# A change to a kernel

A Trainium2 kernel in Tile. Each change is traced through the code before it is run; then its result is given, and at the end why.

## The inputs

From the reference program:

~~~python
D_MODEL = 2048
BATCH = 1
SEQ = 256
DEPTH = 2
CHUNK = 64
N_MIXERS = 4
EPS = 1e-6
N_MOD = 6
CONV_WIDTH = 31
GLA_HEADS = 4
GLA_DK = D_MODEL // (2 * GLA_HEADS)
GLA_DV = D_MODEL // GLA_HEADS
GLA_GATE_RANK = 16
GLA_GATE_TEMP = 16.0
RET_HEADS = 8
RET_DK = D_MODEL // RET_HEADS
RET_DV = 2 * RET_DK
ROPE_BASE = 10000.0
SGU_CHUNK = 128
SGU_HEADS = 8
SGU_WIDTH = 2 * D_MODEL
SGU_HEAD_DIM = SGU_WIDTH // SGU_HEADS
FFN_HIDDEN = 5632
FFN_CONV_WIDTH = 3
GLA_IN = 2 * GLA_HEADS * GLA_DK + 2 * GLA_HEADS * GLA_DV + GLA_GATE_RANK
RET_IN = 2 * RET_HEADS * RET_DK + 2 * RET_HEADS * RET_DV
kernel_name = 'hybrid_streaming_encoder_interleaved'
_drawn_inputs = setup_inputs
def setup_inputs(seed: int = 0) -> dict:
    key = jax.random.key(seed)
    ks = iter(jax.random.split(key, 32))
    f32 = jnp.float32
    def nrm(shape, scale):
        return jax.random.normal(next(ks), shape, f32) * scale
    D, F = D_MODEL, FFN_HIDDEN
    nA, nB, nC, nD = (_n_uses(m) for m in range(N_MIXERS))
    return {
        'x': nrm((BATCH, SEQ, D), 1.0),
        'c': nrm((BATCH, D), 1.0),
        'ada_w': nrm((DEPTH, D, N_MOD * D), 0.5 * D ** -0.5),
        'ada_b': nrm((DEPTH, N_MOD * D), 0.02),
        'norm_g': 1.0 + nrm((DEPTH, 4, D), 0.05),
        'ffn_w_in': nrm((DEPTH, D, 2 * F), D ** -0.5),
        'ffn_conv_w': nrm((DEPTH, FFN_CONV_WIDTH, F), FFN_CONV_WIDTH ** -0.5),
        'ffn_conv_b': nrm((DEPTH, F), 0.02),
        'ffn_w_out': nrm((DEPTH, F, D), F ** -0.5),
        'cm_w_in': nrm((nA, D, 2 * D), D ** -0.5),
        'cm_dw_w': nrm((nA, CONV_WIDTH, D), CONV_WIDTH ** -0.5),
        'cm_dw_b': nrm((nA, D), 0.02),
        'cm_ln_g': 1.0 + nrm((nA, D), 0.05),
        'cm_ln_b': nrm((nA, D), 0.05),
        'cm_w_out': nrm((nA, D, D), D ** -0.5),
        'gla_w_in': nrm((nB, D, GLA_IN), D ** -0.5),
        'gla_w_gate': nrm((nB, GLA_GATE_RANK, GLA_HEADS * GLA_DK), GLA_GATE_RANK ** -0.5),
        'gla_b_gate': nrm((nB, GLA_HEADS * GLA_DK), 0.1),
        'gla_norm_g': 1.0 + nrm((nB, GLA_DV), 0.05),
        'gla_w_out': nrm((nB, GLA_HEADS * GLA_DV, D), (GLA_HEADS * GLA_DV) ** -0.5),
        'ret_w_in': nrm((nC, D, RET_IN), D ** -0.5),
        'ret_w_out': nrm((nC, RET_HEADS * RET_DV, D), (RET_HEADS * RET_DV) ** -0.5),
        'sgu_w_in': nrm((nD, D, 2 * SGU_WIDTH), D ** -0.5),
        'sgu_ln_g': 1.0 + nrm((nD, SGU_WIDTH), 0.05),
        'sgu_ln_b': nrm((nD, SGU_WIDTH), 0.05),
        'sgu_w_s': nrm((nD, SGU_HEADS, SGU_CHUNK, SGU_CHUNK), SGU_CHUNK ** -0.5),
        'sgu_b_s': 1.0 + nrm((nD, SGU_HEADS, SGU_CHUNK), 0.1),
        'sgu_w_out': nrm((nD, SGU_WIDTH, D), SGU_WIDTH ** -0.5),
    }
def setup_inputs(seed=0):
    import zlib
    import numpy as np
    out = dict(_drawn_inputs(seed))
    spreads = {}
    factors = {'ffn_conv_b': 7.492,
     'cm_dw_b': 3.849,
     'cm_ln_g': 2.767,
     'cm_ln_b': 2.882,
     'gla_b_gate': 4.272,
     'gla_norm_g': 4.15}
    for name, (base, spread) in spreads.items():
        noise = np.random.default_rng([zlib.crc32(name.encode()), seed]).standard_normal(out[name].shape)
        drawn = base * np.exp(spread * noise) if base else spread * noise
        out[name] = __import__('jax').numpy.asarray(drawn.astype(out[name].dtype))
    for name, factor in factors.items():
        out[name] = (out[name] * factor).astype(out[name].dtype)
    return out
~~~

## The kernel

This version passes the check below. Parts that the changes do not touch are left out, as marked.

~~~python
from contextlib import ExitStack
import concourse.bass as bass
import concourse.tile as tile
from concourse import mybir
from concourse._compat import with_exitstack
F32 = mybir.dt.float32
F32R = mybir.dt.float32r
BF16 = mybir.dt.bfloat16
AF = mybir.ActivationFunctionType
ALU = mybir.AluOpType
P = 128
D = 2048
KT = D // P
T = 256
FH = 5632
NF = FH // P
CW = 31
FW = 3
CH = 64
# ... lines 20 to 30 stand in the diff
        "qk0 v0 decays0 factors0 "
        "qk1 v1 decays1 scores0 factors1 "
        "qk2 outputs0 v2 gate00 gate10 norm0 decays2 gated0 scores1 factors2 "
        "qk3 outputs1 v3 gate01 gate11 norm1 decays3 gated1 scores2 factors3 "
# ... lines 35 to 42 stand in the diff
C_DWB = C_AB + 2 * 6 * KT
C_LNG = C_DWB + KT
C_LNB = C_LNG + KT
C_FW = C_LNB + KT
C_FB = C_FW + 2 * FW * NF
C_BG = C_FB + 2 * NF
C_GN = C_BG + 8
NPAR = C_GN + 4
class Stream:
    def __init__(self, tc, ctx, items, ada_row, ada_col, raw_bufs=4, split_bufs=4):
# ... lines 53 to 57 left out
        self.raw = ctx.enter_context(tc.tile_pool(name="raw", bufs=raw_bufs))
        self.parts = ctx.enter_context(tc.tile_pool(name="parts", bufs=split_bufs))
        self.cols = None
        self.ahead = raw_bufs
        self.loaded = 0
        self.done = 0
        self.pos = 0
        self.raws = {}
        self.tiles = {}
        self.late = []
        self.spare = {}
        self.sums = []
        self.hold = None
        self.first = SPLIT_FIRST
        self.index = {it["key"]: i for i, it in enumerate(items)}
    def load(self, upto):
        while self.loaded < min(upto, len(self.items)):
            it = self.items[self.loaded]
            pool = self.cols if it["early"] else self.raw
# ... lines 77 to 80 left out
    def _process(self, i):
# ... lines 82 to 84 left out
        r = self.raws.pop(i)
        if it["kind"] != "w":
            self.late.append((it, r))
# ... lines 88 to 90 left out
        for s in range(0, it["n"], w):
            if it["key"] in self.spare:
                pool, tag = self.spare[it["key"]][:2]
                hi, lo = (pool.tile([P, w], F32R, tag=tag, name=f"{a}{i}_{s}") for a in ("hi", "lo"))
            else:
                hi = self.parts.tile([P, w], F32R, tag="hi", name=f"hi{i}_{s}")
                lo = self.parts.tile([P, w], F32R, tag="lo", name=f"lo{i}_{s}")
            with self.tc.high_priority(self.first):
                a, v = self.hold[0 if s == 0 else 1] if self.hold else (None, None)
                with self.tc.issue_after(a.ins) if a else ExitStack():
                    nc.scalar.copy(hi[:, :w], r[:, s : s + w])
                with self.tc.issue_after(v.ins) if v else ExitStack():
# ... lines 103 to 105 left out
        self.tiles[i] = (his, los, w)
# ... lines 107 to 131 left out
        for _ in range(n):
# ... lines 133 to 144 left out
class Later(list):
    def __init__(self, make):
        self.make = make
    def need(self, k):
        while len(self) <= min(k, KT - 1):
            self.extend(self.make(len(self)))
@with_exitstack
def trunk_kernel(ctx: ExitStack, tc: tile.TileContext, x, cvec, ccol, adar, adac, adah, par, taps, wgate,
                 cin, cout, gin, gv, gout, fin, fout, out):
    nc = tc.nc
    V, A, G = nc.vector, nc.scalar, nc.gpsimd
    PS = bass.MemoryType.PSUM
    const = ctx.enter_context(tc.tile_pool(name="const", bufs=1))
    hpool = ctx.enter_context(tc.tile_pool(name="hpool", bufs=16))
    ypool = ctx.enter_context(tc.tile_pool(name="ypool", bufs=8))
    dram = ctx.enter_context(tc.tile_pool(name="dram", bufs=2, space=bass.MemoryType.DRAM))
    small = ctx.enter_context(tc.tile_pool(name="small", bufs=2))
    psum1 = ctx.enter_context(tc.tile_pool(name="psum1", bufs=1, space=PS))
# ... lines 163 to 165 left out
    A.dma_start(out=pr[:, :C_DWB], in_=par[:, :C_DWB])
    ones = const.tile([P, P], F32, tag="ones", name="ones")
    G.memset(ones, 1.0)
    epsb = const.tile([P, 1], F32, tag="epsb", name="epsb")
    G.memset(epsb, EPS)
    onec = const.tile([P, 1], F32, tag="onec", name="onec")
    G.memset(onec, 1.0)
    cz = const.tile([P, KT, 32], F32, tag="cz", name="cz")
    G.memset(cz, 0.0)
    table = const.tile([P, 1], F32, tag="table", name="table")
    A.activation(table, onec, AF.Silu)
    A.activation(cz[:, :, 0], cc, AF.Silu)
    cb = const.tile([P, D], F32, tag="cb", name="cb")
    ident = const.tile([P, P], F32, tag="ident", name="ident")
    G.memset(ident, 1.0)
    G.affine_select(out=ident, in_=ident, pattern=[[-1, P]], compare_op=ALU.is_equal, fill=0.0, base=0, channel_multiplier=1)
    mask32 = const.tile([P, 32], F32, tag="mask32", name="mask32")
    V.tensor_add(mask32, ident[:, :32], ident[:, 32:64])
    V.tensor_add(mask32, mask32, ident[:, 64:96])
    V.tensor_add(mask32, mask32, ident[:, 96:])
    X = [[const.tile([P, 512], F32, tag=f"x{t}{c}", name=f"x{t}{c}") for c in range(4)] for t in range(2)]
    mod = {(l, m): const.tile([P, KT], F32, tag=f"m{l}{m}", name=f"m{l}{m}") for l in range(2) for m in range(6)}
    def pc(c, n=1):
        return pr[:, c : c + n]
    items = []
    def item(kind, key, src, n=D):
        early = key[0] == "col" or key[:2] == ("row", 0) and key[2] != 5
        items.append(dict(kind=kind, key=key, src=src, n=n, early=early))
    def wblk(key, src, n=2048):
        item("w", key, src, n)
    rows, cols = [], []
    def fill(n):
        for l, m, k in rows[:n]:
            item("row", ("row", l, m, k), adar[l, m * KT + k])
        del rows[:n]
    def fillc(n):
        for l, m, k, nk, i in cols[:n]:
            item("col", ("col", l, m, k, nk, i), adac[m, k // 4, i] if nk == 4 else adah[1 - m, k // 2, i])
        del cols[:n]
    def ada_step(s):
# ... lines 206 to 212 stand in the diff
        if kind == "col":
            cols.insert(0, (0, m, k0, nk, i))
            fillc(1)
# ... lines 216 to 223 stand in the diff
    n = 0
    for s, (k0, nk, j0, j1) in enumerate(STEPS):
        for i in range((j1 - j0) * nk // 8):
            wblk(("cin", s, i), cin[n])
            n += 1
            for a in range(ADA[s][i]):
                if ada and (s < 2 or s == 3 or s == 2 and a == 0):
                    put(ada.pop(0))
                else:
                    fill(1)
    assert not ada
    gap_cols = list(cols[:4])
    fillc(4)
# ... lines 237 to 244 stand in the diff
    def ffn_items(l):
        for g, (p0, np_) in enumerate(GROUPS):
            for j in range(p0, p0 + np_):
                wblk(("fa", l, j), fin[l, j])
                wblk(("fb", l, j), fin[l, NF + j])
                fill(j > 2)
            for c in range(4):
                for i in range(np_ // 4):
                    wblk(("fo", l, g, c, i), fout[l, p0 // 4 + i, c])
                    fill(g < len(GROUPS) - 1 or c < 3)
    rows += [(0, 5, k) for k in range(KT)]
    rows += [(1, m, k) for k in range(KT) for m in (1, 0)]
    rows += [(1, m, k) for m in (2, 3) for k in range(KT)]
    ffn_items(0)
    rows += [(1, 4, k) for k in range(KT)]
# ... lines 260 to 282 left out
    assert not rows
    rows += [(1, 5, k) for k in range(KT)]
    ffn_items(1)
    assert not rows
    def ada_row(key, r):
        _, l, m, k = key
        with tc.issue_after(apool["ln"].ins) if "ln" in apool and l == 0 else ExitStack():
            V.tensor_tensor_reduce(out=r, in0=r, in1=cb, scale=1.0, scalar=0.0, op0=ALU.mult, op1=ALU.add,
                                   accum_out=mod[l, m][:, k : k + 1])
    def ada_col(key, r):
        _, l, m, k0, nk, i = key
        n = nk * P
        if i == 0:
            apool["t"] = psum1.tile([P, 512], F32, tag="ada", name=f"ada{l}{m}{k0}")[:, :n]
        ps = apool["t"]
        per = D // n
        for j in range(per):
            kt = per * i + j
            with tc.issue_after(apool["tok"].ins) if "tok" in apool else ExitStack():
                nc.tensor.matmul(ps[32 * (j % 4) : 32 * (j % 4) + 32], cz[:, kt], r[:, j * n : (j + 1) * n],
                                 start=kt < 4, stop=kt >= KT - 4, tile_position=(0, 32 * (j % 4)))
        if i == KT // per - 1:
# ... lines 305 to 318 stand in the diff
    apool = {}
    st = Stream(tc, ctx, items, ada_row, ada_col)
    early = ExitStack()
    st.cols = early.enter_context(tc.tile_pool(name="cols", bufs=4))
    for t in range(2):
        st.load(t + 2)
        for c in range(4):
            nc.sync.dma_start(out=X[t][c], in_=x[t, :, c * 512 : (c + 1) * 512])
    st.load(5)
    nc.sync.dma_start(out=cb, in_=cvec.to_broadcast([P, D]))
    nc.sync.dma_start(out=pr[:, C_DWB:], in_=par[:, C_DWB:])
    pp = {"ps": ctx.enter_context(tc.tile_pool(name="psum", bufs=6, space=PS))}
    def mm_blocks(keys, act, nk=KT):
        parts = [st.get(key, 1 if key is keys[-1] else 0) for key in keys]
        pss = [pp["ps"].tile([P, 2 * T], F32, tag="ps", name="ps_" + "_".join(map(str, key))) for key in keys]
        run = 2 if isinstance(act, Later) and len(act) < nk else RUN
        for k0 in range(0, nk, run):
            if isinstance(act, Later):
                act.need(k0 + run + 2)
            for ps, (hi, lo) in zip(pss, parts):
                for k in range(k0, k0 + run):
                    nc.tensor.matmul(ps, hi(k * P), act[k], start=k == 0, stop=False)
                for k in range(k0, k0 + run):
                    nc.tensor.matmul(ps[:, :T], lo(k * P), act[k][:, :T], start=False, stop=k == nk - 1)
        return pss
    def mm_block(key, act, nk=KT):
        return mm_blocks([key], act, nk)[0]
    def evac(ps, dst):
        t = small.tile([P, T], F32, tag="t", name="t", bufs=3)[: ps.shape[0]]
        A.copy(t, ps[:, T:])
        V.tensor_add(dst, ps[:, :T], t)
    def split(src, dst):
        A.copy(dst[:, :T], src)
        V.tensor_sub(dst[:, T:], src, dst[:, :T].bitcast(F32))
    def token_squares(src, ss, t, c):
        junk = small.tile([P, 512], BF16, tag="sq", name="junk", bufs=3)
        return A.activation(junk, src, AF.Square, accum_out=ss[t][:, c : c + 1])
    def new_sums(name):
        return [small.tile([P, 4], F32, tag=f"ss{t}", name=f"ss{name}{t}") for t in range(2)]
    def token_rstd(ss, name):
        r = small.tile([P, 1], F32, tag="tr", name="tr" + name)
        V.tensor_reduce(r, ss, mybir.AxisListType.X, ALU.add)
        A.activation(r, r, AF.Sqrt, bias=epsb, scale=1.0 / D)
        V.reciprocal(r, r)
        return r
    def warm(func, src):
        d = small.tile([P, 1], F32, tag="warm", name="warm")
        A.activation(d, src[:, :1], func, scale=0.0, bias=onec)
    def rstd_of(acc, n, name):
        r = small.tile([P, T], F32, tag="rstd", name=name, bufs=1)
        A.activation(r, acc, AF.Sqrt, bias=epsb, scale=1.0 / n)
        V.reciprocal(r, r)
        return r
    def add_bias(l, m):
        ks = [k for k in range(KT) if ("row", l, m, k) in st.index]
        a, n = ks[0], len(ks)
        for k in range(0, KT, 4):
            if k not in ks:
                st.upto(("col", l, m, k, 4, 3))
        st.upto(("row", l, m, a + n - 1))
        V.tensor_add(mod[l, m][:, a : a + n], mod[l, m][:, a : a + n], pc(C_AB + l * 96 + m * KT + a, n))
    def scale_gain(l, which, sc, a=0, n=KT):
        g = pc(C_NG + l * 64 + which * KT + a, n)
        V.scalar_tensor_tensor(mod[l, sc][:, a : a + n], mod[l, sc][:, a : a + n], 1.0, g, ALU.add, ALU.mult)
    def token_diag(ss, name):
        r = token_rstd(ss, name)
        dg = small.tile([P, P], F32, tag="dgx", name="dgx" + name, bufs=2)
        apool["dg"] = V.tensor_scalar_mul(dg, ident, r)
        return dg
    def h_tiles(l, which, sh, sc, dg, ks):
        hs = []
        for k0 in ks[::2]:
            ps = pp["ps"].tile([P, 2, T], F32, tag="ps", name=f"ps_h{l}{which}_{k0}")
            for k in (k0, k0 + 1):
                for t in range(2):
                    nc.tensor.matmul(ps[:, k - k0, t * P : (t + 1) * P], X[t][k // 4][:, (k % 4) * P : (k % 4 + 1) * P],
                                     dg[t], start=True, stop=True)
            for k in (k0, k0 + 1):
                n = ps[:, k - k0]
# ... lines 398 to 408 stand in the diff
    def pre_norm(l, which, sh, sc, dg):
        add_bias(l, sh)
        add_bias(l, sc)
        scale_gain(l, which, sc)
        st.prepare(1, 0)
        st.hold = (None, apool["x"]), (apool["sq"], apool["dg"])
        st.prepare(2, 0)
        st.hold = None
        return Later(lambda k: h_tiles(l, which, sh, sc, dg, range(k, k + 2)))
    def gate_rows(l, which, gate, room=None):
        add_bias(l, gate)
        V.tensor_mul(mod[l, gate], mod[l, gate], pc(C_NG + l * 64 + which * KT, KT))
        row = dram.tile([KT, P], F32, tag="row", name=f"row{l}{which}")
        with nc.allow_non_contiguous_dma("2048 numbers"):
            G.dma_start(out=row.rearrange("k p -> p k"), in_=mod[l, gate])
        gs = []
        for c in range(4):
            g = room[c].rearrange("p (a b) -> p a b", b=P) if room else hpool.tile([P, 4, P], F32, tag="h", name=f"g{l}{which}{c}")
            G.dma_start(out=g, in_=row[4 * c : 4 * c + 4].unsqueeze(0).to_broadcast([P, 4, P]))
            gs.append(g.rearrange("p a b -> p (a b)"))
        return gs
    def token_products(pv, t, parts, act, kt, nk):
# ... lines 431 to 434 left out
        nc.tensor.matmul(pv, ah, wh, start=kt == 0, stop=False)
        nc.tensor.matmul(pv, ah, wl, start=False, stop=False)
        apool["tok"] = nc.tensor.matmul(pv, al, wh, start=False, stop=kt == nk - 1)
    def mm_tokens(key, act, nk, each, last=False):
        pv = [pp["ps"].tile([P, 512], F32, tag="ps", name="ps_" + "_".join(map(str, key)) + f"_{t}") for t in range(2)]
        if last:
            n = nk // 4
            parts = [st.get(key + (i,), 0 if i == n - 1 else 1) for i in range(n)]
            for t in range(2):
                for kt in range(nk):
                    token_products(pv[t], t, parts[kt // 4], act, kt, nk)
                each(t, pv[t])
            return
        for i in range(nk // 4):
            parts = st.get(key + (i,), 1)
            for kk in range(4):
                for t in range(2):
                    token_products(pv[t], t, parts, act, 4 * i + kk, nk)
        for t in range(2):
            each(t, pv[t])
    def keep_clock(src, tag="ada"):
        pool = psum1 if tag == "ada" else pp["ps"]
        ps = pool.tile([P, 512], F32, tag=tag, name="clock")
        nc.tensor.matmul(ps[:, : src.shape[-1]], ident, src, start=True, stop=True)
    def post_norm(l, which, t, ss, ys, last=False):
        if t and not last:
            for c in range(2):
                keep_clock(ys[t, c])
# ... lines 463 to 476 stand in the diff
        ss = new_sums(f"y{l}{which}")
        ys, dg, gs = {}, {}, []
        for c in range(4):
            def each(t, pv):
# ... lines 481 to 488 stand in the diff
                if c == 3:
                    dg[t] = post_norm(l, which, t, ss, ys)
            mm_tokens((name, c), act, KT, each, c == 3)
        return dg
    def conv_mixer(l):
# ... lines 494 to 500 stand in the diff
                    token_squares(X[t][c], ss, t, c)
            dg = [token_diag(ss[t], f"in{t}") for t in range(2)]
# ... lines 503 to 542 stand in the diff
                    Y[j] = pool.tile([P, 2, T], F32, tag=tag, name=f"pair{j}")
                    A.copy(Y[j], ps)
                    return
                V.tensor_add(Y[j], Y[j], ps)
# ... lines 547 to 574 stand in the diff
            A.activation(cb, cb, AF.Silu)
# ... lines 576 to 582 stand in the diff
                        st.flush()
                        st.finish()
                        after = step_tiles(s + 1)
                    for j in range(j0 + per * i, j0 + per * i + per):
                        ps = pp["ps"].tile([P, 2, T], F32, tag="ps", name=f"ps_cin{s}_{j}")
                        for b in range(2):
                            for k in range(nk):
                                o = ((j % per * 2 + b) * nk + k) * P
                                ah, al = hs[k][:, :T], hs[k][:, T:]
                                nc.tensor.matmul(ps[:, b], hi(o), ah, start=k == 0, stop=False)
                                nc.tensor.matmul(ps[:, b], hi(o), al, start=False, stop=False)
# ... lines 594 to 612 stand in the diff
            r = small.tile([P, T], F32, tag="rstd", name="r_ln", bufs=1)
            us = []
            line = []
            def queue(f, *args):
                with tc.issue_after(line[-1].ins) if line else ExitStack():
                    line.append(f(*args))
            def center(j):
                if j < KT:
                    queue(V.tensor_sub, zs[j], zs[j], mu)
            def low(j):
                if j >= 0:
                    queue(V.tensor_sub, us[j][:, T:], zs[j], us[j][:, :T].bitcast(F32))
            with tc.high_priority(SPLIT_FIRST):
                queue(V.scalar_tensor_tensor, part_a, acc["m"], 1.0 / D, part_a, ALU.mult, ALU.add)
                queue(V.tensor_add, mu, mean_a, part_a)
                A.activation(part_a, part_a, AF.Square)
                queue(V.scalar_tensor_tensor, r, acc["v"], 1.0 / D, part_a, ALU.mult, ALU.subtract)
                queue(V.tensor_scalar_max, r, r, 0.0)
                A.activation(r, r, AF.Sqrt, bias=epsb)
                warm(AF.Silu, r)
# ... lines 633 to 638 stand in the diff
                    us.append(hpool.tile([P, 2 * T], F32R, tag="h", name=f"uc{j}"))
                    A.copy(us[j][:, :T], zs[j])
                    low(j - 2)
                    center(j + 3)
                low(KT - 2)
# ... lines 644 to 650 stand in the diff
            st.ahead = 4
        pp["u"] = ctx.enter_context(tc.tile_pool(name="upool", bufs=16))
        return dg
    def ffn(l, dg, last):
        hs = pre_norm(l, 2, 3, 4, dg)
        ss = new_sums(f"y{l}3")
        ys, dg = {}, {}
        with tc.tile_pool(name="ff", bufs=2) as ff:
            for g, (p0, np_) in enumerate(GROUPS):
                us = []
                for j in range(p0, p0 + np_):
# ... lines 662 to 669 left out
                    A.activation(cv, a, AF.Identity, bias=pc(C_FB + l * NF + j), scale=pc(c0 + 2))
                    V.scalar_tensor_tensor(cv[:, 1:], a[:, : T - 1], pc(c0 + 1), cv[:, 1:], ALU.mult, ALU.add)
                    V.scalar_tensor_tensor(cv[:, 2:], a[:, : T - 2], pc(c0), cv[:, 2:], ALU.mult, ALU.add)
                    A.activation(cv, cv, AF.Silu)
# ... lines 674 to 678 left out
                    u = pp["u"].tile([P, 2 * T], F32R, tag="u", name=f"u{l}_{j}")
                    split(b, u)
                    us.append(u)
                if g == len(GROUPS) - 1:
                    gs = gate_rows(l, 3, 5)
                    st.spare["fo", l, g, 3, 1] = hpool, "h", 512
                for c in range(4):
                    def each(t, pv):
                        if g == 0:
                            ys[t, c] = ypool.tile([P, 512], F32, tag="y", name=f"yf{l}_{t}{c}")
                            A.copy(ys[t, c], pv)
                            return
                        V.tensor_add(ys[t, c], ys[t, c], pv)
                        if g == len(GROUPS) - 1:
# ... lines 693 to 699 stand in the diff
                    mm_tokens(("fo", l, g, c), us, np_, each, end)
        return dg
    def gla_mixer(l, dg):
        hs = pre_norm(l, 0, 0, 1, dg)
        with tc.tile_pool(name="gl", bufs=1) as gl:
            mask = gl.tile([P, P], F32, tag="mask", name="mask")
            G.memset(mask, 1.0)
            G.affine_select(out=mask, in_=mask, pattern=[[-1, P]], compare_op=ALU.is_gt, fill=0.0, base=0, channel_multiplier=1)
            G.memset(mask[CH:, :CH], 0.0)
            ps, q00 = mm_blocks([("g",), ("q", 0, 0)], hs)
# ... lines 710 to 712 left out
            q, k, v, r, of, squares, us = {}, {}, {}, {}, {}, {}, []
            def queries_keys(h):
                qt = ypool.tile([P, 2 * T], F32, tag="y", name=f"q{h}")
                kt = ypool.tile([P, 2 * T], F32, tag="y", name=f"k{h}")
                for b in range(2):
                    ps = q00 if h == b == 0 else mm_block(("q", h, b), hs)
                    q[h, b] = qt[:, b * T : (b + 1) * T]
                    t = small.tile([P, T], F32, tag="t", name="t", bufs=3)
                    A.activation(t, ps[:, T:], AF.Copy, scale=1.0 / 16)
                    V.scalar_tensor_tensor(q[h, b], ps[:, :T], 1.0 / 16, t, ALU.mult, ALU.add)
# ... lines 723 to 726 left out
            def values(h):
                def each(t, pv):
                    v[h, t] = ypool.tile([P, 512], F32, tag="y", name=f"v{h}{t}")
                    A.copy(v[h, t], pv)
                mm_tokens(("v", h), hs, KT, each)
            def after(key):
                return tc.issue_after(apool[key].ins) if key in apool else ExitStack()
            def decays(h):
                gw = free[:16, T:]
                nc.sync.dma_start(out=gw, in_=wgate[:, h * T : (h + 1) * T])
                zs, es, bls = [], [], []
                for b in range(2):
                    n = f"{h}{b}"
                    ps = pp["ps"].tile([P, 2 * T], F32, tag="ps", name="pz" + n)
                    nc.tensor.matmul(ps[:, :T], gw[:, b * P : (b + 1) * P], glow, start=True, stop=True)
                    z = gl.tile([P, T], F32, tag=f"z{b}", name="z" + n, bufs=2)
                    A.activation(z, ps[:, :T], AF.Identity, bias=pc(C_BG + 2 * h + b))
                    e = gl.tile([P, T], F32, tag=f"ep{b}", name="ep" + n, bufs=2)
                    V.scalar_tensor_tensor(e, z, -1.0, z, ALU.mult, ALU.min)
                    zs.append(z)
                    es.append(e)
                with after("silu"):
                    for e in es:
                        A.activation(e, e, AF.Exp)
                    for e in es:
                        apool["exp"] = A.activation(e, e, AF.Ln, bias=onec)
                for b in range(2):
                    z, e = zs[b], es[b]
                    V.scalar_tensor_tensor(z, z, 0.0, e, ALU.min, ALU.subtract)
                    for c in range(0, T, CH):
                        V.tensor_tensor_scan(z[:, c : c + CH], ones[:, :CH], z[:, c : c + CH], 0.0, ALU.mult, ALU.add)
                    bl = gl.tile([P, 4], F32, tag=f"bl{b}", name=f"bl{h}{b}", bufs=2)
# ... lines 759 to 768 left out
                    ex = small.tile([P, T], F32, tag="sq", name="ex" + n, bufs=3)
# ... lines 770 to 791 left out
                pf = pp["ps"].tile([P, 512], F32, tag="ps", name=f"pf{h}")
                pb = pp["ps"].tile([P, 512], F32, tag="ps", name=f"pb{h}")
# ... lines 794 to 809 left out
                S = gl.tile([P, T + P], F32, tag="S", name=f"S{h}")
# ... lines 811 to 816 left out
            def outputs(h, S):
                for i in range(4):
                    o = i * P
                    po = pp["ps"].tile([P, 512], F32, tag="ps", name=f"po{h}{i}")
# ... lines 821 to 825 left out
                    sq = small.tile([P, T], F32, tag="sq", name=f"sqo{h}{i}", bufs=3)
# ... lines 827 to 832 left out
            def norm(h):
                acc = psum1.tile([P, T], F32, tag="acc", name=f"acco{h}")
# ... lines 835 to 844 left out
            def gated(h, i):
                V.tensor_mul(r[h, i], r[h, i], of[h, i])
                u = pp["u"].tile([P, 2 * T], F32R, tag="u", name=f"o{h}{i}")
                split(r[h, i], u)
                us.append(u)
            parts = {}
            for step, h in GLA_ORDER:
                if step == "qk":
                    queries_keys(h)
                elif step == "v":
                    values(h)
                elif step == "decays":
                    parts[h] = decays(h)
                elif step == "factors":
                    parts[h] = factors(h, *parts[h])
                elif step == "scores":
                    parts[h] = scores(h, *parts[h])
                elif step == "outputs":
                    outputs(h, parts.pop(h))
                elif step == "norm":
                    norm(h)
                elif step == "gate0":
                    gate(h, 0)
                elif step == "gate1":
# ... lines 869 to 875 left out
        with tc.tile_pool(name="go", bufs=8) as go:
            st.spare["gout", 3, 1] = hpool, "h", 512
            st.spare["gout", 3, 2] = go, "go", 512
# ... lines 879 to 883 left out
_DRAM = [
    ("x", (2, P, D)), ("cvec", (1, D)), ("ccol", (P, KT)),
    ("adar", (2, 96, P, D)), ("adac", (6, 4, 4, P, D)), ("adah", (2, 2, 2, P, D)), ("par", (P, NPAR)), ("taps", (P, KT * 32)), ("wgate", (16, 1024)),
    ("cin", (32, P, D)), ("cout", (4, 4, P, D)), ("gin", (33, P, D)), ("gv", (4, 4, P, D)), ("gout", (4, 4, P, D)),
    ("fin", (2, 2 * NF, P, D)), ("fout", (2, FH // 512, 4, P, D)),
]
def program():
    import concourse.bacc as _bacc
    nc = _bacc.Bacc("TRN2", target_bir_lowering=False, num_devices=1)
    args = [nc.dram_tensor(f"in_{n}", s, F32, kind="ExternalInput").ap() for n, s in _DRAM]
    args.append(nc.dram_tensor("out_0_dram", (2, P, D), F32, kind="ExternalOutput").ap())
    with tile.TileContext(nc) as tc:
        trunk_kernel(tc, *args)
    return nc
def layout(inp):
    import numpy as np
    g = {k: np.asarray(v) for k, v in inp.items() if not k.startswith(("ret_", "sgu_"))}
    def cols(a):
        return a.reshape(-1, P).T
    def blocks(w):
        k, n = w.shape
        return w.reshape(k // P, P, n // P, P).transpose(2, 1, 0, 3).reshape(n // P, P, k)
# ... lines 906 to 913 stand in the diff
        fw, cols(g["ffn_conv_b"]), cols(g["gla_b_gate"]), cols(g["gla_norm_g"]),
    ], axis=1)
    gw = g["gla_w_in"][0]
    ci = blocks(g["cm_w_in"][0])
    ci = np.stack([ci[:KT], ci[KT:]], axis=1).reshape(KT, 2, P, KT, P)
    ci = [ci[j0:j1, :, :, k0 : k0 + nk].reshape(-1, 8 // nk, 2, P, nk, P).transpose(0, 3, 1, 2, 4, 5).reshape(-1, P, D)
          for k0, nk, j0, j1 in STEPS]
    ah = g["ada_w"][0].reshape(2, 8, P, 6, 8, T)[:, :, :, 1::-1, :2].transpose(3, 4, 0, 2, 1, 5)
    wr = np.concatenate([gw[:, :2048], gw[:, 4096:6160], np.zeros((D, 112), gw.dtype)], axis=1)
    res = dict(
        x=g["x"].reshape(2, P, D), cvec=g["c"], ccol=g["c"].reshape(KT, P).T,
        adar=g["ada_w"].transpose(0, 2, 1).reshape(2, 96, P, D),
        adac=g["ada_w"][0].reshape(4, 4, P, 6, 4, 512).transpose(3, 4, 0, 2, 1, 5).reshape(6, 4, 4, P, D), adah=ah, par=par, taps=late, wgate=g["gla_w_gate"][0],
        cin=np.concatenate(ci), cout=tokblocks(g["cm_w_out"][0]), gin=blocks(wr), gv=tokblocks(gw[:, 2048:4096]), gout=tokblocks(g["gla_w_out"][0]),
        fin=np.stack([blocks(w) for w in g["ffn_w_in"]]), fout=np.stack([tokblocks(w) for w in g["ffn_w_out"]]),
    )
    return {f"in_{n}": np.ascontiguousarray(res[n]).reshape(s) for n, s in _DRAM}
def kernel(**inputs):
    import numpy as np
# ... lines 933 to 935 left out
    return np.asarray(r.results[0]["out_0_dram"]).reshape(1, T, D)
~~~

## The check

Each version is built for the chip and then run in the instruction-level simulator with its race detector on. The run must end, and the outputs must be finite and agree with the reference within bounds. A version can fail by a data race, a semaphore race, a deadlock, NaN or inf, wrong values, a read of memory that it has not written, or a refusal by the build. The simulator fills memory that was never written with NaN and refuses most reads of bytes that still belong to an earlier tile. Tile gives a tile its slot at its first write; tiles of one tag take their slots in the order in which the code first writes them, while other ready work may be reordered; a deadlock over slots is found when the kernel is built.

## Change 1, to the kernel above

~~~diff
--- before.py
+++ after.py
@@ -20,11 +20,11 @@
 EPS = 1e-6
 SPLIT_FIRST = 200
 RUN = 8
-LAG = 2
-NA = 10
+LAG = 1
+NA = 12
 STEPS = ((0, 2, 0, 16), (2, 2, 0, 16), (4, 4, 0, 16), (8, 4, 0, 8), (12, 4, 0, 8), (8, 8, 8, 16))
-ADA = ((2, 1, 1, 0), (3, 3, 2, 0), (1, 1, 2, 1, 2, 1, 2, 1), (3, 3, 2, 0), (2, 3, 3, 2), (2, 2, 2, 2, 2, 1, 1, 0))
-COLS = {2: (0, 4), 4: (8, 16)}
+ADA = ((2, 1, 1, 0), (3, 3, 2, 0), (1, 1, 2, 1, 2, 1, 2, 1), (3, 3, 2, 0), (3, 3, 3, 3), (2,) * 8)
+COLS = {4: (12, 16)}
 GLA_ORDER = [
     (w[:-1], int(w[-1]))
     for w in (
@@ -35,8 +35,7 @@
         "gate02 outputs2 gate12 norm2 gated2 scores3 gate03 outputs3 gate13 norm3 gated3"
     ).split()
 ]
-COLS_COUT = (0, 0, 0, 0), (1, 1, 1, 1), (1, 1, 1, 1), (0, 0, 0, 0)
-ROWS_COUT = (0, 0, 0, 1), (1, 1, 2, 1), (2, 1, 1, 1), (0, 0, 0, 0)
+ROWS_COUT = (1, 1, 1, 1), (1, 1, 1, 1), (1, 2, 1, 1), (0, 0, 0, 0)
 GROUPS = ((0, 16), (16, 16), (32, 12))
 C_NG = 0
 C_AB = C_NG + 2 * 4 * KT
@@ -206,7 +205,7 @@
         nk = STEPS[s][1]
         if nk == 2:
             return [(s, "col", m, i) for m in (1, 0) for i in range(2)]
-        return [e for i in range(4) for e in ((s, "col", 1, i), (s, "row", 0, i))]
+        return [e for i in range(4) for e in ((s, "col" if s == 2 else "row", 1, i), (s, "row", 0, i))]
     def put(e):
         s, kind, m, i = e
         k0, nk = STEPS[s][:2]
@@ -216,8 +215,8 @@
         else:
             rows.insert(0, (0, m, k0 + i))
             fill(1)
-    cols += [(0, m, k, 4, i) for m in (2, 4) for k in range(*COLS[m], 4) for i in range(4)]
-    rows += [(0, m, k) for m in (2, 3, 4) for k in range(KT) if m == 3 or not COLS[m][0] <= k < COLS[m][1]]
+    cols += [(0, m, k, 4, i) for m in COLS for k in range(*COLS[m], 4) for i in range(4)]
+    rows += [(0, m, k) for m in (2, 3, 4) for k in range(KT) if m not in COLS or not COLS[m][0] <= k < COLS[m][1]]
     for e in ada_step(0):
         put(e)
     ada = [e for s in range(1, 5) for e in ada_step(s)]
@@ -237,8 +236,6 @@
     for c in range(4):
         for i in range(4):
             wblk(("cout", c, i), cout[i, c])
-            n = COLS_COUT[c][i]
-            fillc(n)
             fill(ROWS_COUT[c][i])
     assert not cols
     assert not rows
@@ -305,14 +302,16 @@
             trs = []
             for h in range(0, n, T):
                 tr = small.tile([P, T], F32, tag="sq", name=f"adat{l}{m}{k0}{h}", bufs=3)
-                V.transpose(out=tr, in_=ps[:, h : h + T])
+                with tc.issue_after(apool["r"].ins) if "r" in apool else ExitStack(), tc.high_priority(SPLIT_FIRST):
+                    V.transpose(out=tr, in_=ps[:, h : h + T])
                 trs.append(tr.rearrange("p (c a i) -> p c a i", a=4, i=32))
             def sums():
                 pt = apool["sums"](f"adas{l}{m}{k0}")
                 for c, tr in enumerate(trs):
                     for a in range(4):
-                        nc.tensor.matmul(pt[32 * a : 32 * a + 32, 2 * c : 2 * c + 2], mask32, tr[:, :, a, 0],
-                                         start=True, stop=True, tile_position=(0, 32 * a))
+                        with tc.issue_after(apool["tok"].ins) if "tok" in apool else ExitStack():
+                            nc.tensor.matmul(pt[32 * a : 32 * a + 32, 2 * c : 2 * c + 2], mask32, tr[:, :, a, 0],
+                                             start=True, stop=True, tile_position=(0, 32 * a))
                 with tc.high_priority(SPLIT_FIRST):
                     V.tensor_add(mod[l, m][:, k0 : k0 + nk], pt[:, :nk], pc(C_AB + l * 96 + m * KT + k0, nk))
             st.sums.append(sums)
@@ -398,11 +397,8 @@
                 h = hpool.tile([P, 2 * T], F32R, tag="h", name=f"h{l}{which}_{k}")
                 f = small.tile([P, T], F32, tag="t", name="hn", bufs=3)
                 a1, s1 = mod[l, sc][:, k : k + 1], mod[l, sh][:, k : k + 1]
-                A.activation(h[:, :T], n, AF.Identity, bias=s1, scale=a1)
-                if k % 2:
-                    A.activation(f, n, AF.Identity, bias=s1, scale=a1)
-                else:
-                    V.tensor_scalar(f, n, a1, s1, ALU.mult, ALU.add)
+                A.activation(f, n, AF.Identity, bias=s1, scale=a1)
+                V.tensor_copy(h[:, :T], f)
                 V.tensor_sub(h[:, T:], f, h[:, :T].bitcast(F32))
                 hs.append(h)
         return hs
@@ -463,14 +459,14 @@
         r = token_rstd(ss[t], f"y{l}{which}{t}")
         sx = new_sums(f"x{l}{which}{t}")
         if t and not last:
-            keep_clock(ys[t, 3])
+            keep_clock(ys[t, 2])
         for c in range(4):
             apool["x"] = V.scalar_tensor_tensor(X[t][c], ys[t, c], r, X[t][c], ALU.mult, ALU.add)
             if last:
                 nc.sync.dma_start(out=out[t, :, c * 512 : (c + 1) * 512], in_=X[t][c])
             else:
                 token_squares(X[t][c], sx, t, c)
-                if t:
+                if t and c < 3:
                     keep_clock(X[t][c])
         return None if last else token_diag(sx[t], f"x{l}{which}{t}")
     def proj_out(name, act, l, which, gate, room=None):
@@ -481,8 +477,11 @@
                 if not gs:
                     gs.extend(gate_rows(l, which, gate, room))
                 y = ypool.tile([P, 512], F32, tag="y", name=f"y{l}{which}_{t}{c}")
+                if c == 3:
+                    apool["sq"] = token_squares(pv, ss, t, c)
                 V.tensor_mul(y, pv, gs[c])
-                apool["sq"] = token_squares(pv, ss, t, c)
+                if c < 3:
+                    apool["sq"] = token_squares(pv, ss, t, c)
                 ys[t, c] = y
                 if c == 0 and t == 1:
                     warm(AF.Sqrt, y)
@@ -494,7 +493,7 @@
         with early as cx:
             st.ahead = 8
             cm = cx.enter_context(tc.tile_pool(name="cm", bufs=2))
-            tp = cm.tile([P, KT, 4, 8], F32, tag="tp", name="tp", bufs=1)
+            tp = cm.tile([P, KT, 32], F32, tag="tp", name="tp", bufs=1)
             ss = new_sums("in")
             for t in range(2):
                 for c in range(4):
@@ -503,40 +502,66 @@
             hs = []
             Y, zs = {}, {}
             on_pe = []
-            zrs = [cm.tile([P, 4, 28 + T], F32, tag=f"zr{i}", name=f"zr{i}", bufs=1) for i in range(3)]
-            for zr in zrs:
-                G.memset(zr, 0.0)
+            zps = [cm.tile([P, 32 + T], F32, tag=f"zp{i}", name=f"zp{i}", bufs=1) for i in range(3)]
+            for zp in zps:
+                G.memset(zp[:, :32], 0.0)
             def step_tiles(s):
                 k0, nk = STEPS[s][:2]
-                if nk == 4:
-                    V.tensor_add(mod[l, 0][:, k0 : k0 + nk], mod[l, 0][:, k0 : k0 + nk], pc(C_AB + l * 96 + k0, nk))
+                for m in range(2):
+                    if ("row", l, m, k0) in st.index:
+                        V.tensor_add(mod[l, m][:, k0 : k0 + nk], mod[l, m][:, k0 : k0 + nk], pc(C_AB + l * 96 + m * KT + k0, nk))
                 scale_gain(l, 0, 1, k0, nk)
                 return h_tiles(l, 0, 0, 1, dg, range(k0, k0 + nk))
             added, squared, done = [], [], []
             mean_a = cm.tile([P, T], F32, tag="mean", name="mean_a", bufs=1)
             part_a = cm.tile([P, T], F32, tag="part", name="part_a", bufs=1)
-            def squares(j):
+            acc = {}
+            def squares(js):
                 n = len(squared)
                 if n == 0:
+                    acc["q"] = psum1.tile([P, T], F32, tag="acc", name="acc_q")
+                elif n == NA:
+                    qa = cm.tile([P, T], F32, tag="sq0", name="qa", bufs=1)
+                    A.activation(qa, acc["q"], AF.Copy, scale=1.0 / 32)
                     acc["v"] = psum1.tile([P, T], F32, tag="acc", name="acc_v")
-                sq = small.tile([P, T], F32, tag="sq", name=f"sq{j}", bufs=3)
-                V.tensor_sub(sq, zs[j], mean_a)
-                A.activation(sq, sq, AF.Square)
-                nc.tensor.matmul(acc["v"], ones, sq, start=n == 0, stop=n == KT - 1)
-                squared.append(j)
-            acc = {}
-            def mean_add(j):
+                    nc.tensor.matmul(acc["v"], ones, qa, start=True, stop=False)
+                sqs = []
+                for i, j in enumerate(js):
+                    sq = cm.tile([P, T], F32, tag=f"sq{i}", name=f"sq{j}", bufs=1)
+                    V.tensor_sub(sq, zs[j], mean_a)
+                    A.activation(sq, sq, AF.Square)
+                    sqs.append(sq)
+                sums("q", "v", n, sqs)
+                squared.extend(js)
+            def sums(few, all_, n, tiles):
+                for i, z in enumerate(tiles):
+                    if n < NA:
+                        nc.tensor.matmul(acc[few][32 * i : 32 * i + 32], ones[:, :32], z, start=n == 0, stop=n == NA - 4,
+                                         tile_position=(0, 32 * i))
+                    else:
+                        nc.tensor.matmul(acc[all_], ones, z, start=all_ == "m" and n == NA, stop=n == KT - 1)
+            def mean_add():
                 n = len(added)
-                if n in (0, NA):
-                    acc["m"] = (psum1 if n == 0 else pp["ps"]).tile([P, 2 * T], F32, tag="acc" if n == 0 else "ps", name=f"acc_m{n}")[:, :T]
-                nc.tensor.matmul(acc["m"], ones, zs[j], start=n in (0, NA), stop=n in (NA - 1, KT - 1))
-                added.append(j)
-                if n == NA - 1:
-                    A.activation(mean_a, acc["m"], AF.Copy, scale=1.0 / (NA * P))
+                js = done[: 4 if n < NA else 1]
+                if n < NA and len(js) < 4 or not js:
+                    return
+                del done[: len(js)]
+                if n == 0:
+                    acc["p"] = psum1.tile([P, T], F32, tag="acc", name="acc_p")
+                elif n == NA:
+                    acc["m"] = pp["ps"].tile([P, 2 * T], F32, tag="ps", name="acc_m")[:, :T]
+                sums("p", "m", n, [zs[j] for j in js])
+                added.extend(js)
+                if n + 4 == NA:
+                    A.activation(part_a, acc["p"], AF.Copy, scale=1.0 / 32)
+                    pm = pp["ps"].tile([P, 2 * T], F32, tag="ps", name="acc_a")[:, :T]
+                    nc.tensor.matmul(pm, ones, part_a, start=True, stop=True)
+                    A.activation(mean_a, pm, AF.Copy, scale=1.0 / (NA * P))
                     V.tensor_scalar_mul(part_a, mean_a, NA / KT - 1.0)
-                if n >= NA - 1:
-                    for i in added[len(squared) :][: 3 if n < KT - 1 else KT]:
-                        squares(i)
+            def square_add():
+                n = len(squared)
+                if len(added) >= NA and n < len(added):
+                    squares(added[n : n + (4 if n < NA else 1)])
             def gather(j, ps, last):
                 if j not in Y:
                     pool, tag = (hpool, "h") if j < 8 else (ypool, "y")
@@ -547,28 +572,43 @@
                 if last:
                     g = small.tile([P, T], F32, tag="t", name="g", bufs=3)
                     A.activation(g, Y[j][:, 1], AF.Sigmoid)
-                    zs[j] = z = Y[j][:, 1]
-                    zp = Y[j][:, 0]
-                    V.tensor_mul(zp, zp, g)
-                    zr = zrs[j % 3]
-                    zd = dram.tile([4, 32, T], F32, tag="zd", name=f"zd{j}", bufs=3)
-                    G.dma_start(out=zd.rearrange("b n t -> (b n) t"), in_=zp)
-                    for i in range(4):
-                        G.dma_start(out=zr[32 * i : 32 * i + 32, :, 28 + i :], in_=zd.rearrange("b n t -> n b t")[:, :, : T - i])
+                    zs[j] = Y[j][:, 1]
+                    V.tensor_mul(zps[j % 3][:, 32:], Y[j][:, 0], g)
                     on_pe.append(j)
+            def conv_taps(j):
+                pss = [pp["ps"].tile([P, 2, T], F32, tag="ps", name=f"ps_taps{j}_{b}") for b in range(2)]
+                for h in range(2):
+                    zt = cm.tile([P, 16, 32], F32, tag="zt", name="zt", bufs=2)
+                    V.tensor_mul(zt, tp[:, j, 16 * h : 16 * h + 16].unsqueeze(2).to_broadcast([P, 16, 32]),
+                                 mask32.unsqueeze(1).to_broadcast([P, 16, 32]))
+                    for a in range(4 * h, 4 * h + 4):
+                        for b in (0, 2, 1, 3):
+                            for c in range(min(4, CW - 4 * a)):
+                                d = 4 * a + c
+                                nc.tensor.matmul(pss[b // 2][32 * c : 32 * c + 32, b % 2], zt[32 * b : 32 * b + 32, d % 16],
+                                                 zps[j % 3][32 * b : 32 * b + 32, 32 - d : 32 - d + T],
+                                                 start=a == 0 and b % 2 == 0, stop=d + 4 >= CW, tile_position=(32 * b, 32 * c))
+                zc = cm.tile([P, 4, T], F32, tag="zc", name="zc")
+                for b in range(2):
+                    A.copy(zc[:, 2 * b : 2 * b + 2], pss[b])
+                return zc
+            def conv_sum(j, zc):
+                ps = pp["ps"].tile([P, 2 * T], F32, tag="ps", name=f"ps_conv{j}")[:, :T]
+                for b in range(4):
+                    nc.tensor.matmul(ps[32 * b : 32 * b + 32], mask32, zc[:, b], start=True, stop=True, tile_position=(0, 32 * b))
+                A.activation(zs[j], ps, AF.Identity, bias=pc(C_DWB + j))
+            summing = []
             def conv():
-                j = on_pe.pop(0)
-                ps = pp["ps"].tile([P, 2 * T], F32, tag="ps", name=f"ps_conv{j}")[:, :T]
-                for a in range(8):
-                    if a % 4 == 0:
-                        zt = cm.tile([P, 4, 4, 32], F32, tag="zt", name="zt", bufs=2)
-                        V.tensor_mul(zt, tp[:, j, :, a : a + 4].rearrange("p b a -> p a b").unsqueeze(3).to_broadcast([P, 4, 4, 32]),
-                                     mask32.unsqueeze(1).unsqueeze(1).to_broadcast([P, 4, 4, 32]))
-                    for b in range(4):
-                        nc.tensor.matmul(ps[32 * b : 32 * b + 32], zt[:, a % 4, b], zrs[j % 3][:, b, 28 - 4 * a : 28 - 4 * a + T],
-                                         start=a == 0, stop=a == 7, tile_position=(0, 32 * b))
-                A.activation(zs[j], ps, AF.Identity, bias=pc(C_DWB + j))
-                return j
+                old = summing[:]
+                summing.clear()
+                if on_pe:
+                    j = on_pe.pop(0)
+                    summing.append((j, conv_taps(j)))
+                for j, zc in old:
+                    conv_sum(j, zc)
+                mean_add()
+                square_add()
+                done.extend(j for j, _ in old)
             apool["sums"] = lambda name: psum1.tile([P, 2 * T], F32, tag="acc", name=name)
             st.upto(("col", l, 0, 0, 2, 1))
             hs = step_tiles(0)
@@ -576,7 +616,7 @@
             for s, (k0, nk, j0, j1) in enumerate(STEPS):
                 per, end = 8 // nk, (j1 - j0) * nk // 8 - 1
                 if s == 2:
-                    nc.sync.dma_start(out=tp.rearrange("p j b a -> p (j b a)"), in_=taps)
+                    nc.sync.dma_start(out=tp.rearrange("p j d -> p (j d)"), in_=taps)
                 for i in range(end + 1):
                     hi, lo = st.get(("cin", s, i))
                     if s < 4 and i == end:
@@ -594,19 +634,15 @@
                                 nc.tensor.matmul(ps[:, b], lo(o), ah, start=False, stop=k == nk - 1)
                         gather(j, ps, k0 + nk == KT)
                         if len(on_pe) > LAG:
-                            z = conv()
-                            for i in done:
-                                mean_add(i)
-                            done[:] = [z]
+                            conv()
                 hs, before = (before + hs if s == 4 else after), hs
             apool["sums"] = lambda name: pp["ps"].tile([P, 2 * T], F32, tag="ps", name=name)
             st.prepare(2)
-            while on_pe:
-                z = conv()
-                for i in done:
-                    mean_add(i)
-                done[:] = [z]
-            mean_add(*done)
+            while on_pe or summing:
+                conv()
+            while len(squared) < KT:
+                mean_add()
+                square_add()
             zs = [zs[j] for j in range(KT)]
             warm(AF.Sqrt, mean_a)
             mu = cm.tile([P, T], F32, tag="mu", name="mu", bufs=1)
@@ -633,6 +669,7 @@
                 for j in range(3):
                     center(j)
                 queue(V.reciprocal, r, r)
+                apool["r"] = line[-1]
                 for j in range(KT):
                     queue(V.tensor_mul, zs[j], zs[j], r)
                     A.activation(zs[j], zs[j], AF.Silu, bias=pc(C_LNB + j), scale=pc(C_LNG + j))
@@ -644,7 +681,8 @@
                 low(KT - 1)
                 apool["ln"] = line[-1]
             st.upto(("col",) + gap_cols[-1], False)
-            room = [zr.rearrange("p a b -> p (a b)")[:, a * 512 : (a + 1) * 512] for zr in zrs[:2] for a in range(2)]
+            room = [cm.tile([P, 4, T], F32, tag="zc", name=f"gs{i}") for i in range(2)]
+            room = [r.rearrange("p a b -> p (a b)")[:, a * 512 : (a + 1) * 512] for r in room for a in range(2)]
             for i in (1, 2):
                 st.spare["cout", 3, i] = st.cols, "raw", D
             dg = proj_out("cout", us, l, 1, 2, room)
@@ -693,7 +731,9 @@
                             apool["sq"] = token_squares(ys[t, c], ss, t, c)
                             if c == 0 and t == 1:
                                 warm(AF.Sqrt, ys[1, c])
-                            V.tensor_mul(ys[t, c], ys[t, c], gs[c])
+                            y = pv if c == 3 else ys[t, c]
+                            V.tensor_mul(y, ys[t, c], gs[c])
+                            ys[t, c] = y
                             if c == 3:
                                 dg[t] = post_norm(l, 3, t, ss, ys, last)
                     end = g == len(GROUPS) - 1 and c == 3
@@ -906,8 +946,7 @@
     def tokblocks(w):
         return w.reshape(-1, 4, P, 4, 512).transpose(0, 3, 2, 1, 4).reshape(-1, 4, P, D)
     dw = g["cm_dw_w"][0]
-    late = np.concatenate([dw[::-1], np.zeros((32 - CW, D), dw.dtype)]).reshape(8, 4, KT, 4, 32)
-    late = late.transpose(1, 4, 2, 3, 0).reshape(P, KT * 32)
+    late = np.concatenate([dw[::-1], np.zeros((32 - CW, D), dw.dtype)]).reshape(32, KT, P).transpose(2, 1, 0).reshape(P, KT * 32)
     fw = g["ffn_conv_w"].reshape(2, FW, NF, P).transpose(3, 0, 2, 1).reshape(P, 2 * NF * FW)
     par = np.concatenate([
         cols(g["norm_g"]), cols(g["ada_b"]), cols(g["cm_dw_b"]), cols(g["cm_ln_g"]), cols(g["cm_ln_b"]),
~~~

### Trace

1. Hunks in order.
- Constants: `LAG` 1, `NA` 12, new `ADA`, `COLS`, `ROWS_COUT`; `COLS_COUT` goes.
- `ada_step`, `cols`, `rows`: scale parts of steps 3 and 4 and all of m=2 become rows.
- `ada_col`: ordering edges on "r" and "tok".
- `h_tiles`: `f` from ScalarE, hi half by `V.tensor_copy` into F32R.
- `post_norm`, `proj_out`: `keep_clock` sources, order of `token_squares`.
- `tp` reshaped, `zrs` replaced by `zps`; `step_tiles` adds bias per row.
- `squares`, `sums`, `mean_add`, `square_add`: psum1 tag "acc", tags sq0 to sq3.
- `conv_taps`, `conv_sum`, `conv`: row and column tiles, tags "ps", "zt", "zc".
- Drain loops; `room` from "zc".
- `ffn`: for c == 3 the product goes into `pv`.
- `layout`: `late`.

2. Do the item counts meet the asserts? Initial rows: m=2 16, m=3 16, m=4 12, total 44. `ada` holds 4 + 8 + 8 + 8 = 28. Puts: s0 4, s1 8, s2 8 (a == 0), s3 8, total 28, so `assert not ada` holds. Fills: s2 has 11 − 8 = 3, s4 12, s5 16, cout 4 + 4 + 5 = 13; total 44. `cols` holds 4 entries, all taken by `fillc(4)`. The counts agree.

3. Bias. `("row", l, m, k0) in st.index` is true for m=0 at k0 = 4, 8, 12 and for m=1 at 8, 12; column parts get theirs in `sums()`. Step 3's entries are put in s1 (4) and s2 (first 4), step 4's in s2 (last 4) and s3 i=0,1 (4)... that list has 8 + ... entries: order is step1 4 (s0), step2 8 (s1), step3 8 (s2), step4 8 (s3). Each step's entries therefore stand before `st.flush()` at i == end of the step before. In `add_bias(0, 4)`, ks is 0..11 and k=12 goes to the column key, which exists. For m=2, ks is all 16.

4. `conv_taps` values. `tp[p, j, d]` is `dw[30-d]` of channel 128j+p, so `zt[p, d%16, n]` is that tap where p%32 == n. Tile (b, c) computes tap d times `zps[32b+n, 32-d+t]`, input at t−d. The column start runs from 32 (d=0), the first data column, to 2 (d=30), inside the memset pad. At a=7, `min(4, 31-28)` = 3. `stop` is true for d = 27..30, one per quadrant. `conv_sum` adds the four quadrants with `mask32` and places block b at partitions 32b. The arithmetic is right.

5. Written-bits. `pss[0]` is one 2 KiB bank: b=0 in columns 0..255, b=1 in 256..511. At a=0, b=0 has `start=True` on each quadrant c, and b=1 follows with `start=False`. The Trainium skill, "PSUM — Partial Sum Buffer", gives this idiom: first flag only on the first matmul in the bank × quadrant, later groups on disjoint columns overwrite. No later start occurs, so no written bit is cleared again.

6. Bank conflict between row tiles? `tile_position=(32 * b, 32 * c)` makes b the row tile. `pss[b // 2][32c : 32c+32, b % 2]` puts row tiles 0 and 1 in `pss[0]`, row tiles 2 and 3 in `pss[1]`, each on the same quadrants c. The issue order at a=0 is b=0 (c 0..3, bank A), b=2 (bank B), b=1 (bank A), b=3 (bank B); a=1 starts with b=0 (bank A) again. The same PSUM page states that different row tiles may not access one bank at the same time, that software must synchronise them, and that same bank × quadrant writes from different row tiles raise a collision. The Trainium skill, "TensorE: Matmul & The Clock Gate", states that matmuls start and end in program order but that different row groups run concurrently, about 4 ns apart. So b=0, c=0 and b=1, c=0 are eight instructions apart, roughly 32 ns, while each streams 256 fp32 columns, over 100 ns. The four b=2 matmuls use other sub-arrays and do not hold b=1 back. Tile gives two TensorE instructions queue order only, which is insufficient across row tiles in one bank; without a wait or an explicit drain between them, these row tiles need their own PSUM tiles. No wait is written between them. The removed `conv` used `tile_position=(0, 32 * b)`, one row tile, so this exposure is new. It arises at the first call, j=0: a bank conflict that the order `(0, 2, 1, 3)` spaces out and does not close.

7. `zps` rotation. With `LAG` 1, `gather(j)` writes `zps[j % 3]`, and `conv()` pops when two are pending: gather 0, gather 1, taps 0, gather 2, taps 1, gather 3 overwrites slot 0 after taps 0. Ordered by the tile's own history.

8. Statistics. Call k runs taps k and `conv_sum(k-1)`, and extends `done` afterwards. `mean_add` first fires in call 5 (0..3), then 9, then 13 (8..11, n+4 == 12), which reads `acc_p` into `part_a` and writes `mean_a`. `acc_p` quadrant i sums three tiles, replicated on 32 partitions; scale 1/32 and `ones` give the sum over 12·128 channels. `square_add` in call 13 opens `acc_q` after `acc_p` is read; n=4 in call 14, n=8 in call 15 with `stop`. Call 14 adds tile 12 into `acc_m` with `start`. Call 16 has n == 12: `qa` on tag sq0 is written after sq8's matmul, `acc_v` follows the read of `acc_q`, and sq12 takes sq0 after the `qa` matmul. The last loop adds tile 15, then squares 13, 14, 15, with `stop` at n=15. "acc" users of `apool["sums"]` come earlier or switch to "ps". The chain of single slots has no cycle.

9. Slots of "ps" (6). From call 14 `acc_m` holds one; taps take two, freed by the copies to `zc`; `ps_conv` one, `ps_cin` one. "zc" has 2: zc(k) needs zc(k−2), read in call k−1. `gs0`, `gs1` follow the last `conv_sum`. Both fit.

10. Edges. `apool["r"]` is set before the gap columns are processed by `st.upto(..., False)`; the reciprocal depends on no gap column transpose. The "tok" edge points at an earlier matmul. What `st.finish` does with `sums` is left out.

11. `ffn`, c == 3. `V.tensor_mul(pv, ys, gs[3])` writes fp32 to PSUM from SBUF inputs, which is legal. `keep_clock(ys[t, 0..1])`, `keep_clock(ys[t, 2])` and `X[t][c]` are SBUF, so TensorE never reads `pv`. The `scalar_tensor_tensor` has one PSUM tensor input. `token_squares` reads the ypool tile before the rebinding. Both `pv` tiles are held only through `post_norm`, whose clock uses tag "ada".

12. `h_tiles`: `h[:, :T]` is written by the copy before the subtraction reads it. Whether VectorE `tensor_copy` may output float32r the Trainium skill does not say; `V.tensor_sub` already writes that dtype. SBUF: `zrs` 3·4544 = 13632 bytes go; `zps` 3456, `zc` 8192, sq0..3 4096 come, 15744; `zt` is unchanged. Growth is 2112 bytes, and the total cannot be formed.

13. Weighing. Counts, values, written-bits and slots close. The finding is step 6: row tiles 0 and 1 (and 2 and 3) write one bank × quadrant with only queue order between them, on every schedule, from the first `conv_taps`. A space refusal from 2 KiB growth or a float32r copy refusal would come earlier but is only possible. A pass would need the intervening matmuls on the other bank to count as ordering, and no cited rule grants that. The forecast is a PSUM bank conflict.

Verdict before the run: it fails with a data race (chance of passing: 36 in 100).

### Result

The version failed with a data race.

~~~text
PsumBankConflict: PSUM bank conflict (core 0): PE WRITE(ps_taps0_0_1921) and the earlier PE WRITE(ps_taps0_0_1921) both use PSUM bank 6, partitions 0-31, and nothing orders them: the earlier instruction is PE instruction #1145 and engine PE is only synchronized with PE instructions through #1120. PSUM collision: two Tensor Engine matmuls from different row tiles (stationary operands at SBUF partitions 0 and 32, tiling mode 32x32) write the same PSUM bank quadrant (partitions 0-31 and 0-31) without ordering. The PE array runs different row tiles of one tiling mode concurrently; on trn2 this is NRT error 1004 (PSUM_COLLISION) at 4 or more fp32 columns per matmul and silently wrong sums at 1-2 columns.
Prior Instruction I-1925 :  PE Matmult wait:S[DVE_49]>=173 out=[dt.float32@ps_taps0_0_1921_set:[[512, 32], [1, 256]]] in=[dt.float32@zp0_181_set+32:[[288, 32], [1, 256]], dt.float32@zt_1923_set:[[512, 32], [1, 32]]] start_tensor_calc=True stop_tensor_calc=False tile_size=(32, 32) tile_position=(0, 0) 
Current Instruction I-1933 :  PE Matmult out=[dt.float32@ps_taps0_0_1921_set+256:[[512, 32], [1, 256]]] in=[dt.float32@zp0_181_set+9248:[[288, 32], [1, 256]], dt.float32@zt_1923_set+16384:[[512, 32], [1, 32]]] start_tensor_calc=False stop_tensor_calc=False tile_size=(32, 32) tile_position=(32, 0) 
~~~

## Trying a fix

Step 6 found it: I-1925 is the `b=0, c=0` matmul and I-1933, eight matmuls later, `b=1, c=0`. Both write `ps_taps0_0` in bank 6, partitions 0-31, from tile positions (0, 0) and (32, 0). Each row tile needs its own bank.

~~~diff
--- before.py
+++ after.py
@@ -577,5 +577,5 @@
                     on_pe.append(j)
             def conv_taps(j):
-                pss = [pp["ps"].tile([P, 2, T], F32, tag="ps", name=f"ps_taps{j}_{b}") for b in range(2)]
+                pss = [pp["ps"].tile([P, 2 * T], F32, tag="ps", name=f"ps_taps{j}_{b}")[:, :T] for b in range(4)]
                 for h in range(2):
                     zt = cm.tile([P, 16, 32], F32, tag="zt", name="zt", bufs=2)
@@ -586,10 +586,10 @@
                             for c in range(min(4, CW - 4 * a)):
                                 d = 4 * a + c
-                                nc.tensor.matmul(pss[b // 2][32 * c : 32 * c + 32, b % 2], zt[32 * b : 32 * b + 32, d % 16],
+                                nc.tensor.matmul(pss[b][32 * c : 32 * c + 32], zt[32 * b : 32 * b + 32, d % 16],
                                                  zps[j % 3][32 * b : 32 * b + 32, 32 - d : 32 - d + T],
-                                                 start=a == 0 and b % 2 == 0, stop=d + 4 >= CW, tile_position=(32 * b, 32 * c))
+                                                 start=a == 0, stop=d + 4 >= CW, tile_position=(32 * b, 32 * c))
                 zc = cm.tile([P, 4, T], F32, tag="zc", name="zc")
-                for b in range(2):
-                    A.copy(zc[:, 2 * b : 2 * b + 2], pss[b])
+                for b in range(4):
+                    A.copy(zc[:, b], pss[b])
                 return zc
             def conv_sum(j, zc):
~~~

Four one-bank tiles separate the row tiles, and each bank's quadrants get their own `start`. Reuse of a slot waits for the ScalarE copy. Four tap tiles plus `acc_m` hold five of the six "ps" slots; the copies free the four before `conv_sum` needs another, so no cycle is expected. SBUF use is unchanged. The remaining risk is a later fault in the new statistics or bounds that the first stop hid. Chance of passing: 82 in 100.

The patched version passed the check.

The run confirms that one PSUM tile per row tile satisfies the check, and that later code runs with it; the patched version was not run on a chip. The patch cures the fault and keeps the row and column tiling. It gives up "ps" slots: the taps take four of six instead of two, each half used. A wait between row tiles would also order their writes.

## Why change 1 failed

The rule comes from the Trainium skill, "PSUM — Partial Sum Buffer": different row tiles may not access one bank at the same time, software must synchronise them, and disjoint columns do not help. The earlier `conv` used `tile_position=(0, 32 * b)`, a single row tile, where queue order suffices. A chip can be harmed (this kernel was not run on one): that page measured error 1004 at 4 or more fp32 columns, and these matmuls write 256.

The trace in hindsight. Step 6 decided it: it named the two matmuls, the tile and the first call. Step 3 first misplaced entries, "Step 3's entries are put in s1 (4) and s2 (first 4)"; they go in s2, all 8, and step 4's 8 in s3, as the step then corrected. The build passed and the run reached `conv_taps`, which settles the doubts of step 12 on space and the float32r copy. The patched version differs only in `conv_taps`, which supports steps 2, 7, 8 and 11 in simulation. Step 9 counted two tap tiles; with four, and `acc_m`, the six slots still suffice. Steps 3 and 10 rested on left-out lines of `Stream`; the 32 ns of step 6 was an estimate, not run.

To carry over. When a change gives matmuls different row positions in `tile_position`, map each row tile to its PSUM tile and bank, and check that no two row tiles of one tiling mode write one bank × quadrant without a wait or an explicit drain. Disjoint columns or interleaved matmuls to another bank are not ordering.
